# A change to a kernel

A Trainium2 kernel in raw Bass. Each change is traced through the code before it is run; then its result is given, and at the end why.

## The inputs

From the reference program:

~~~python
D_MODEL = 1024
BATCH = 1
SEQ = 256
DEPTH = 2
DEC_BATCH = 1
DEC_SEQ = 32
PAST_LEN = 128
CHUNK = 64
EPS = 1e-6
ROPE_THETA = 10000.0
NEG = -1e30
A_HEADS = 8
A_KV_HEADS = 2
A_GROUP = A_HEADS // A_KV_HEADS
A_HEAD_DIM = 64
WINDOW = 128
WIN_CHUNKS = WINDOW // CHUNK
A_SCALE = A_HEAD_DIM ** -0.5
B_HEADS = 8
B_NOPE = 64
B_ROPE = 32
B_V = 64
B_QK = B_NOPE + B_ROPE
Q_LORA = 256
KV_LORA = 128
B_SCALE = B_QK ** -0.5
Q_BLOCK = 128
MIX_WIDTH = A_HEADS * A_HEAD_DIM + B_HEADS * B_V
S0 = A_HEADS * A_HEAD_DIM
S1 = S0 + A_KV_HEADS * A_HEAD_DIM
S2 = S1 + A_KV_HEADS * A_HEAD_DIM
S3 = S2 + Q_LORA
S4 = S3 + KV_LORA
IN_WIDTH = S4 + B_ROPE
D_FF = 2816
N_EXPERTS = 8
TOP_K = 2
N_DENSE = (DEPTH + 1) // 2
N_MOE = DEPTH // 2
kernel_name = 'hybrid_swa_sink_mla_streaming_step'
~~~

The reference program's inputs, by name, type and shape:

~~~text
x_prompt: float32 [1, 256, 1024]
x_sample: float32 [1, 32, 1024]
cache_swa_k: float32 [2, 1, 128, 2, 64]
cache_swa_v: float32 [2, 1, 128, 2, 64]
cache_mla_ckv: float32 [2, 1, 128, 128]
cache_mla_krope: float32 [2, 1, 128, 32]
ln_attn: float32 [2, 1024]
w_in: float32 [2, 1024, 1184]
a_q_norm: float32 [2, 64]
a_k_norm: float32 [2, 64]
a_sinks: float32 [2, 8]
b_cq_norm: float32 [2, 256]
b_w_uq: float32 [2, 256, 768]
b_ckv_norm: float32 [2, 128]
b_w_ukv: float32 [2, 128, 1024]
b_qn_norm: float32 [2, 64]
b_qr_norm: float32 [2, 32]
b_kn_norm: float32 [2, 64]
b_kr_norm: float32 [2, 32]
w_o: float32 [2, 1024, 1024]
ln_ffn: float32 [2, 1024]
ffn_w_gate: float32 [1, 1024, 2816]
ffn_w_up: float32 [1, 1024, 2816]
ffn_w_down: float32 [1, 2816, 1024]
moe_router: float32 [1, 1024, 8]
moe_w_gate: float32 [1, 8, 1024, 2816]
moe_w_up: float32 [1, 8, 1024, 2816]
moe_w_down: float32 [1, 8, 2816, 1024]
~~~

## The kernel

This version passes the check below. Parts that the changes do not touch are left out, as marked.

~~~python
from contextlib import ExitStack
import concourse.bass as bass
from concourse import mybir
F32 = mybir.dt.float32
F32R = mybir.dt.float32r
I32 = mybir.dt.int32
U32 = mybir.dt.uint32
ALU = mybir.AluOpType
ACT = mybir.ActivationFunctionType
AX_X = mybir.AxisListType.X
P = 128
D = 1024
KD = D // P
SEQ, DEC = 256, 32
TOK = SEQ + DEC
ROWS = [P, P, DEC]
TOFF = [0, P, 2 * P]
CHUNK, WINDOW = 64, 128
HEADS, KVH, HD = 8, 2, 64
GRP = HEADS // KVH
NOPE, ROPE, VD, QK = 64, 32, 64, 96
# ... lines 22 to 26 left out
FT = DFF // P
NE = 8
DEPTH = 2
EPS = 1e-6
A_SCALE, B_SCALE = HD ** -0.5, QK ** -0.5
KEYS = 4
KOFF = [0, 128, 256, 384]
NKEY = 416
KROWS = [P, P, P, DEC]
KT_OF_TILE = [0, 1, 3]
KEYS_OF = [(0, 1), (0, 2), (2, 4)]
# ... lines 38 to 46 stand in the diff
DENSE_PAIRS, MOE_PAIRS = 3, 4
SLOT_W = 2048
ABSENT = 1000.0
CONST = {}
# ... lines 51 to 57 left out
GAIN = {}
# ... lines 59 to 63 left out
GAIN_W = _at
ITEMS = [("k", 2), ("k", 0), ("q", 0), ("k", 1), ("q", 1), ("q", 2), ("k", 3)]
# ... lines 66 to 75 left out
def weight_plan():
# ... lines 77 to 83 left out
            plan += DENSE
            plan += [None] * (-len(plan) % RING)
# ... lines 86 to 115 stand in the diff
    for l in range(DEPTH):
        jobs += [("h", l, t) for t in range(3)]
        jobs += [(kind, l, *n) for kind, *n in FRONT]
# ... lines 119 to 141 left out
def build(nc, a, out, consts):
# ... lines 143 to 145 left out
    for n, key in enumerate(plan):
# ... lines 147 to 152 left out
    before = {}
    for n, key in enumerate(plan):
# ... lines 155 to 159 left out
    for n, key in enumerate(plan):
        if key is not None and key not in DENSE:
            tally[n % RING] += 1
            used_at[key] = tally[n % RING]
    EXPERT = expert_plan()
    unit = {key: u for u, key in enumerate(EXPERT)}
# ... lines 166 to 169 left out
    with ExitStack() as ctx:
        def sb(name, shape, dt=F32):
            return ctx.enter_context(nc.sbuf_tensor(name, shape, dt))
        def sem(name):
            return ctx.enter_context(nc.semaphore(name))
        ring = sb("ring", [P, RING, SLOT_W])
        cst = sb("cst", [P, CONST_W])
        gains = sb("gains", [P, DEPTH, GAIN_W])
        ln_rows = sb("ln_rows", [4 * KD, P])
        ln_cols = sb("ln_cols", [P, 4 * KD])
        xres = sb("xres", [P, 3, D])
        ssx = sb("ssx", [P, 3])
        warm = sb("warm", [P, 1])
        rtx = sb("rtx", [P, 3])
        rsx = sb("rsx", [P, 3])
        kc, vc, ckvc, krc = (sb("cache_" + n, [P, DEPTH, w]) for n, w in (("k", KVH * HD), ("v", KVH * HD), ("ckv", KL), ("kr", ROPE)))
        wr = sb("wr", [P, KD, NE])
        yT = sb("yT", [P, 2, 2, TOK])
# ... lines 188 to 193 left out
        slab_w = (nc.sbuf_usable_end - slab_at) // 4 - 32
        sb("slab", [P, slab_w])
        def at(name, offset, shape, dt=F32):
            n = 1
            for s in shape[1:]:
                n *= s
            assert offset + n <= slab_w, (name, offset + n, slab_w)
            return nc.alloc_sbuf_tensor_at(name, shape, dt, offset=slab_at + 4 * offset)
        XN, HT = 0, 3 * D
        PHASE = HT + KD * TOK
        xn = at("xn", XN, [P, 3, D])
        hT = at("hT", HT, [P, KD, TOK])
        w_hi = [at(f"w_hi{i}", PHASE + 2 * SLOT_W * i, [P, SLOT_W], F32R) for i in range(MOE_PAIRS)]
        w_lo = [at(f"w_lo{i}", PHASE + 2 * SLOT_W * i + SLOT_W, [P, SLOT_W], F32R) for i in range(MOE_PAIRS)]
# ... lines 208 to 216 left out
        carve = Carve(PHASE)
# ... lines 218 to 240 left out
        qkb = carve("qkb", 2, HEADS * QK)
        vb = carve("vb", KEYS, HEADS * VD)
# ... lines 243 to 248 stand in the diff
        hT_lo = at("hT_lo", HT, [P, KD, TOK], F32R)
        sg = yT
# ... lines 251 to 280 stand in the diff
        loaded_c = sem("loaded_c")
        loaded_ln = sem("loaded_ln")
        loaded_g = [sem(f"loaded_g{l}") for l in range(DEPTH)]
# ... lines 284 to 294 left out
        xn_ready = sem("xn_ready")
# ... lines 296 to 309 left out
        stored = sem("stored")
        hi_ready = sem("hi_ready")
        lo_ready = sem("lo_ready")
        pair_used = sem("pair_used")
        tok_hi = sem("tok_hi")
        tok_ready = sem("tok_ready")
# ... lines 316 to 340 stand in the diff
        def G(name, l, rows=P):
            at, w = GAIN[name]
            return gains[0:rows, l, at:at + w]
        def pair(key, rows=P):
            p = jobs[key] % 4
            return ps[0:rows, 2 * p:2 * p + 2, :].rearrange("p a b -> p (a b)")
# ... lines 347 to 352 stand in the diff
            eng.wait_ge(bank_free[jobs[key] % 4], jobs[key] // 4 + 1)
        def wait_room(eng, key):
# ... lines 355 to 360 left out
        def norm_no(l, w, t):
            return 3 * (2 * l + w) + t + 1
        def bc(v, n):
            return v.unsqueeze(2).to_broadcast([v.shape[0], v.shape[1], n])
        def bh(v, n):
            return v.unsqueeze(1).to_broadcast([v.shape[0], n, v.shape[1]])
        ND = len(DENSE)
        unit_job = {}
        down_used = {}
        for n, key in enumerate(DENSE):
            if key[0] != "down":
                unit_job[n] = key
            elif key[2] == 5:
# ... lines 374 to 380 stand in the diff
            m = n - DENSE_PAIRS
            if m >= 0:
                if m in unit_job:
                    wait_full(eng, unit_job[m])
                else:
                    eng.wait_ge(pair_used, down_used[m])
        def dense_size(key):
# ... lines 388 to 394 stand in the diff
        @block.sync
        def _(sp):
            for t in range(2):
                sp.dma_start(xres[:, t, :], a["x_prompt"][0, t * P:(t + 1) * P, :]).then_inc(loaded_x, 16)
            sp.dma_start(xres[0:DEC, 2, :], a["x_sample"][0]).then_inc(loaded_x, 16)
            sp.dma_start(cst[:, :], consts).then_inc(loaded_c, 16)
            def source(key):
                kind = key[0]
# ... lines 403 to 425 left out
            for key in plan:
# ... lines 427 to 434 left out
                src, n, w = source(key)
                sp.dma_start(slot(key, n, w), src).then_inc(w_ready[slot_of[key]], 16)
                if key[0] == "uq":
                    if key[1]:
                        wait_full(sp, ("tz", KD - 1))
                    sp.dma_start(w_ukv, a["b_w_ukv"][key[1]]).then_inc(ukv_ready, 16)
            def load_unit(u, e):
# ... lines 442 to 452 stand in the diff
                slot_room(last_in_slot[u])
                load_unit(u, 0)
            def load_expert(j, e):
                after = sp.snap((e + 1) % NE)
                for u in range(RING, len(EXPERT) + RING):
                    sp.wait_ge(lo_ready, j * len(EXPERT) + (ND + u - RING + 1))
# ... lines 459 to 461 left out
            sp.wait_ge(plan_ready, 1)
            rounds = sp.value_load(nround[0:1, 0:1], min_val=1, max_val=ROUNDS)
            with sp.If(rounds > 1):
# ... lines 465 to 470 stand in the diff
            for l in range(DEPTH):
                pool.dma_start(kc[:, l, :], a["cache_swa_k"][l, 0].rearrange("s h d -> s (h d)")).then_inc(loaded_cache, 16)
# ... lines 473 to 478 stand in the diff
                if l == 1:
                    wait_out(pool, ("to", 0, 2))
                for name, (rc, rsn, w) in rot.items():
# ... lines 482 to 487 left out
                    pool.tensor_tensor(rsn[:, :, hw:w], ss[:, :, hw:w], bh(g[:, 0:hw], 2), ALU.mult).then_inc(rot_ready, 1)
                pool.wait_ge(rows_ready, 3 * l + 3)
                for t in range(3):
                    rows = ROWS[t]
# ... lines 492 to 495 left out
                    pool.dma_start(o_c, ckv[0:rows, t, :]).then_inc(stored, 16)
                    pool.dma_start(o_r, kr[0:rows, t, :]).then_inc(stored, 16)
                for t, o_k, o_v in ((1, out["k_p"], out["v_p"]), (2, out["k_s"], out["v_s"])):
# ... lines 499 to 512 stand in the diff
        def _(act):
            A = nc.scalar.activation
            act.dma_start(ln_rows[0:2 * KD, :], a["ln_attn"].rearrange("l (k p) -> (l k) p", p=P)).then_inc(loaded_ln, 16)
            act.dma_start(ln_rows[2 * KD:4 * KD, :], a["ln_ffn"].rearrange("l (k p) -> (l k) p", p=P)).then_inc(loaded_ln, 16)
            act.wait_ge(warm_set, 1)
            def split_hi(src, n, hi, size):
                A(hi[:, 0:size], src[:, 0:size], ACT.Copy).then_inc(hi_ready, 1)
# ... lines 520 to 524 left out
            def moe_hi_part(j, u, first=False):
                s = u % RING
                if first:
# ... lines 528 to 537 stand in the diff
                for t in range(3):
# ... lines 539 to 546 left out
                    A(xn[0:r, t, :], xres[0:r, t, :], ACT.Square, accum_out=ssx[0:r, t:t + 1]).then_inc(sumsq_x, 1)
                    act.wait_ge(sumsq_x, norm_no(l, w, t))
                    A(rtx[0:r, t:t + 1], ssx[0:r, t:t + 1], ACT.Sqrt, bias=C("eps", r), scale=1.0 / D).then_inc(root_x, 1)
            for l in range(DEPTH):
# ... lines 551 to 661 left out
                if l == 0:
# ... lines 663 to 682 left out
                    for n in range(DENSE_PAIRS, ND):
# ... lines 684 to 687 left out
                        if n == DENSE.index(("down", 0, 5)) + DENSE_PAIRS:
# ... lines 689 to 733 stand in the diff
            V = nc.vector
            steps = [0]
            V.memset(warm[:, :], 0.0).then_inc(warm_set, 1)
            def link(ins):
                steps[0] += 1
                ins.then_inc(dve_step, 1)
                dve.wait_ge(dve_step, steps[0])
            dve.wait_ge(ln_done, 1)
            V.tensor_copy(ln_cols[:, :], ps[:, 0, 0:4 * KD]).then_inc(ln_evac, 1)
# ... lines 743 to 749 left out
            def moe_lo_part(j, u, first=False):
                q = u % MOE_PAIRS
                done = ND + u + 1 if first else j * len(EXPERT) + (ND + u + 1)
# ... lines 753 to 783 left out
            for l in range(DEPTH):
# ... lines 785 to 854 left out
                for g in range(STEPS):
# ... lines 856 to 889 left out
                    if g >= 2:
# ... lines 891 to 894 left out
                        c0 = (typ == "b") * 512 + hg * 256
# ... lines 896 to 899 left out
                def add_rows(key, d):
# ... lines 901 to 903 left out
                    free(V.tensor_tensor(xres[0:DEC, 2, d * P:(d + 1) * P], xres[0:DEC, 2, d * P:(d + 1) * P],
                                         v[0:DEC, 2, :], ALU.add), key)
                for d in range(KD):
# ... lines 907 to 917 stand in the diff
                    elif d in SPLIT_AT:
                        moe_lo_part(0, SPLIT_AT.index(d), first=True)
                norm(l, 1)
                if l == 0:
                    for t in range(3):
                        c0, c1 = TOFF[t], TOFF[t] + ROWS[t]
                        dve.wait_ge(tok_hi, t + 1)
                        V.tensor_tensor(hT_lo[:, :, c0:c1], hT[:, :, c0:c1], hT_hi[:, :, c0:c1].bitcast(F32), ALU.subtract)\
                            .then_inc(tok_ready, 1)
# ... lines 927 to 933 left out
                        free(V.tensor_tensor(aa[:, b, :, :], sg[:, b, :, :], u, ALU.mult), ("up", i))
                    def act_low(i):
                        dve.wait_ge(dense_hi, i + 1)
                        V.tensor_tensor(aT_lo[:, 2 * i:2 * i + 2, :], aa[:, i % 2, :, :], aT_hi[:, 2 * i:2 * i + 2, :].bitcast(F32),
                                        ALU.subtract).then_inc(dense_act, 1)
                    for n in range(DENSE_PAIRS, ND):
# ... lines 940 to 943 left out
                        if n == DENSE.index(("down", 0, 5)) + DENSE_PAIRS:
                            for d in range(4):
                                add_rows(("tz", d), d)
# ... lines 947 to 956 stand in the diff
            lp = pair(("router",))
            V.tensor_copy(lg[:, 0:2, :], lp[:, 0:2 * NE].rearrange("p (t e) -> p t e", e=NE))
            free(V.tensor_copy(lg[0:DEC, 2, :], lp[0:DEC, 2 * NE:3 * NE]), ("router",))
# ... lines 960 to 994 left out
            link(V.tensor_scalar(cnt[0:1, 10:11], cnt[0:1, 8:9], 2 * SLOTS + 0.5, 1.0, ALU.is_gt, ALU.add))
            V.tensor_tensor(nround[:, :], cnt[0:1, 9:10], cnt[0:1, 10:11], ALU.add).then_inc(plan_ready, 1)
# ... lines 997 to 1065 stand in the diff
            tr = nc.tensor.transpose
            seen = set()
# ... lines 1068 to 1075 left out
            ident = C("ident")
# ... lines 1077 to 1323 left out
                          start=(u == 0), stop=(u == 2))
            full(ins, key)
# ... lines 1326 to 1432 stand in the diff
        "moe_w_up", "moe_w_down"]
_OUTS = [("y_p", (1, SEQ, D)), ("y_s", (1, DEC, D)), ("k_p", (DEPTH, 1, WINDOW, KVH, HD)), ("v_p", (DEPTH, 1, WINDOW, KVH, HD)),
         ("ckv_p", (DEPTH, 1, SEQ, KL)), ("kr_p", (DEPTH, 1, SEQ, ROPE)), ("k_s", (DEPTH, 1, DEC, KVH, HD)),
         ("v_s", (DEPTH, 1, DEC, KVH, HD)), ("ckv_s", (DEPTH, 1, DEC, KL)), ("kr_s", (DEPTH, 1, DEC, ROPE))]
def shape_constants():
    import numpy as np
    out = np.zeros((P, CONST_W), np.float32)
    def put(name, v):
        at, w = CONST[name]
        out[:, at:at + w] = v
# ... lines 1443 to 1447 left out
    for w, c_name, s_name in ((HD, "c64", "s64"), (ROPE, "c32", "s32")):
        half = w // 2
        inv = np.float32(10000.0) ** (-(np.arange(half, dtype=np.float32) / np.float32(half)))
        for tile in range(2):
            ang = (row + P * tile).astype(np.float32)[:, None] * inv[None, :]
            c, s = np.cos(ang), np.sin(ang)
            at = CONST[c_name][0] + tile * w
# ... lines 1455 to 1483 left out
~~~

## The check

Each version is built for the chip and then run in the instruction-level simulator with its race detector on. The run must end, and the outputs must be finite and agree with the reference within bounds. A version can fail by a data race, a semaphore race, a deadlock, NaN or inf, wrong values, a read of memory that it has not written, or a refusal by the build. The simulator fills memory that was never written with NaN and refuses most reads of bytes that still belong to an earlier tile. The race detector takes semaphore waits and drains, with what follows from them, as order. Queue order serves between TensorE's matmuls and transposes, except in the row-tile case below; on another engine it does not order a compute instruction's write after an earlier compute instruction's read, whatever the distance. It also counts as data races, when nothing orders them, two engines on one PSUM bank and 32-partition quadrant, reads included; two matmuls from different row tiles of one tiling mode into one bank and quadrant; and two Pool instructions in which different Q7 cores both read or both write the same 16 partitions, the cores being counted from each operand's start partition. A wait on an engine's compute instruction covers its earlier compute instructions. Most reads of SBUF or PSUM bytes last written under another tensor's name are refused, padding included.

## Change 1, to the kernel above

~~~diff
--- before.py
+++ after.py
@@ -38,9 +38,11 @@
 SLOTS = P
 ROUNDS = (TOK + SLOTS - 1) // SLOTS
 NJ = NE * ROUNDS
-CW = 512
+CW = 1024
 CHUNKS = (DFF + CW - 1) // CW
 WIDTH = [min(CW, DFF - CW * c) for c in range(CHUNKS)]
+KUNIT = [[2, 2, 2, 2], [2, 2, 2, 2], [2, 2, 1, 1]]
+SPARE = TOK + P
 DW = 2 * P
 DCH = DFF // DW
 RING = 6
@@ -86,30 +88,27 @@
     return plan
 def expert_plan():
     order = []
-    for c in range(CHUNKS + 2):
+    for c in range(CHUNKS + 1):
+        if c == 2:
+            order += [("down", 0, h) for h in range(4)]
         if c < CHUNKS:
-            order += [(m, c, h) for m in ("gate", "up") for h in range(2)]
-        if c >= 2:
-            order += [("down", c - 2, h) for h in range(2)]
-    return order
+            order += [(m, c, h) for m in ("gate", "up") for h in range(4)]
+    return order + [("down", c, h) for c in (1, 2) for h in range(4)]
 def moe_events():
     at = {key: u for u, key in enumerate(expert_plan())}
     ev = {}
-    def put(u, what, c=0):
-        ev.setdefault(u, []).append((what, c))
-    put(at["up", 0, 1] + MOE_PAIRS, "act", 0)
-    put(at["gate", 0, 1] + MOE_PAIRS, "scatter", 0)
-    put(at["gate", 0, 1] + MOE_PAIRS, "scatter", 1)
-    put(at["up", 0, 1] + MOE_PAIRS + 1, "scatter", 2)
-    for c in range(1, CHUNKS):
-        put(at["up", c, 1] + MOE_PAIRS, "act", c)
-        if c == 1:
-            put(at["up", 1, 1] + MOE_PAIRS, "slots")
-        put((at["up", 1, 1] if c == 1 else at["down", c - 2, 1]) + MOE_PAIRS, "turned", c - 1)
-    put(at["up", 2, 1] + MOE_PAIRS + 2, "picks")
-    put(at["down", CHUNKS - 3, 1] + MOE_PAIRS + 1, "tokens")
-    put(at["down", CHUNKS - 3, 1] + MOE_PAIRS + 1, "turned", CHUNKS - 1)
-    put(at["down", CHUNKS - 1, 1] + MOE_PAIRS, "output")
+    def put(key, what, c=0):
+        ev.setdefault(at[key] + MOE_PAIRS, []).append((what, c))
+    put(("gate", 0, 1), "picks")
+    for c in range(CHUNKS):
+        put(("gate", c, 3), "silu", c)
+        put(("up", c, 3), "act", c)
+    put(("up", 0, 3), "table")
+    put(("gate", 1, 1), "turned", 0)
+    put(("gate", 2, 1), "turned", 1)
+    put(("up", 2, 3), "tokens")
+    put(("down", 1, 1), "turned", 2)
+    put(("down", 2, 3), "output")
     return ev
 def psum_plan():
     jobs = []
@@ -243,6 +242,7 @@
         qTb = carve("qTb", HEADS, TOK)
         kTb = carve("kTb", HEADS, NKEY)
         mx, mm, nb, dsk, es, rsum, den, rden = (carve(n, 2, 4) for n in ("mx", "mm", "nb", "dsk", "es", "rsum", "den", "rden"))
+        attention_end = carve.at
         carve = Carve(PHASE + 2 * SLOT_W * DENSE_PAIRS)
         w_ukv = yT[:, :, :, :].rearrange("p a b c -> p (a b c)")[:, 0:HEADS * (NOPE + VD)]
         hT_hi = at("hT_hi", XN, [P, KD, TOK], F32R)
@@ -251,30 +251,35 @@
         aa = carve("aa", 2, 2, TOK)
         aT_hi = carve("aT_hi", FT, TOK, dt=F32R)
         aT_lo = carve("aT_lo", FT, TOK, dt=F32R)
-        xn_lo = at("xn_lo", XN, [P, 3, D], F32R)
         over = Carve(HT)
         xg_hi = over("xg_hi", KD, SLOTS, dt=F32R)
         xg_lo = over("xg_lo", KD, SLOTS, dt=F32R)
         assert over.at <= PHASE
         carve = Carve(PHASE + 2 * SLOT_W * MOE_PAIRS)
-        xn_hi = carve("xn_hi", 3, D, dt=F32R)
         lg, mx8, idf, oh1, oh2, member, goh, gtmp = (carve(n, 3, NE) for n in ("lg", "mx8", "idf", "oh1", "oh2", "member", "goh", "gtmp"))
         dlt = carve("dlt", 3, 4)
         gate = carve("gate", 3, NJ + 1)
         posn = carve("posn", 3, NJ)
         possel = carve("possel", 3, NJ + 1)
         cnt = carve("cnt", 16)
-        pick = carve("pick", 3, SLOTS, dt=F32R)
-        gcol = carve("gcol", 4)
-        gslot = carve("gslot", 1)
-        pickT = carve("pickT", TOK, dt=F32R)
-        xg = yT[:, :, :, :].rearrange("p a b c -> p (a b c)")[:, 0:KD * SLOTS].rearrange("p (k c) -> p k c", k=KD)
-        sgm = gains[:, :, :].rearrange("p l w -> p (l w)")[:, 0:2 * CW].rearrange("p (a b) -> p a b", a=2)
-        act_m = carve("act_m", 2, CW)
+        pcol = carve("pcol", 2)
+        prow = carve("prow", P)
+        pick = carve("pick", 3, SLOTS)
+        tag = carve("tag", 3, 3)
+        next_gate = carve("next_gate", 3)
+        slot_gate = carve("slot_gate", 1)
+        next_row = carve("next_row", 1, dt=U32)
+        slot_row = carve("slot_row", 1, dt=U32)
+        xr = carve("xr", D)
+        sgm = gains[:, :, :].rearrange("p l w -> p (l w)")[:, 0:CW]
+        xs = at("xs", carve.at, [P, 3, D])
+        act_m = carve("act_m", CW)
         am_hi = carve("am_hi", 2, CW // P, SLOTS, dt=F32R)
         am_lo = carve("am_lo", 2, CW // P, SLOTS, dt=F32R)
-        y_hi = carve("y_hi", D, dt=F32R)
-        y_lo = carve("y_lo", D, dt=F32R)
+        y_out = carve("y_out", D)
+        ln_wide = at("ln_wide", carve.at - D, [P, D])
+        spare = ln_wide
+        print("moe", carve.at, "slab", slab_w, "attention", attention_end)
         ps = ctx.enter_context(nc.psum_tensor("ps", [P, 8, 512], F32))
         warm_set = sem("warm_set")
         loaded_x = sem("loaded_x")
@@ -316,25 +321,32 @@
         dense_hi = sem("dense_hi")
         dense_act = sem("dense_act")
         pick_ready = sem("pick_ready")
-        gathered = sem("gathered")
-        xg_rows = sem("xg_rows")
+        table_full = sem("table_full")
+        table_out = sem("table_out")
+        gate_out = sem("gate_out")
+        row_moved = sem("row_moved")
+        spare_set = sem("spare_set")
+        spare_rows = sem("spare_rows")
+        scaled = sem("scaled")
+        rows_saved = sem("rows_saved")
+        wide_in = sem("wide_in")
+        xr_full = sem("xr_full")
+        xgT_full = sem("xgT_full")
         xg_high = sem("xg_high")
         xg_ready = sem("xg_ready")
-        gu_full = [sem("gu_full0"), sem("gu_full1")]
+        gate_full = sem("gate_full")
+        up_full = sem("up_full")
         silu_done = sem("silu_done")
-        gu_free = [sem("gu_free0"), sem("gu_free1")]
-        pickT_full = sem("pickT_full")
-        pickT_free = sem("pickT_free")
+        act_done = sem("act_done")
         aT_full = sem("aT_full")
         aT_high = sem("aT_high")
-        aT_free = sem("aT_free")
+        aT_out = sem("aT_out")
         y_full = sem("y_full")
-        y_high = sem("y_high")
-        y_free = sem("y_free")
-        sc_full = sem("sc_full")
-        sc_free = sem("sc_free")
-        last_full = sem("last_full")
-        moe_done = sem("moe_done")
+        y_taken = sem("y_taken")
+        y_added = sem("y_added")
+        all_added = sem("all_added")
+        xs_rows = nc.dram_tensor("xs_rows", (SPARE, D), F32, kind="Internal").ap()
+        sum_rows = nc.dram_tensor("sum_rows", (SPARE, D), F32, kind="Internal").ap()
         def C(name, rows=P):
             at, w = CONST[name]
             return cst[0:rows, at:at + w]
@@ -347,6 +359,8 @@
         def slot(key, n, w):
             s = slot_of[key]
             return ring[:, s, 0:n * w].rearrange("p (n w) -> p n w", n=n)
+        def wide(b, rows=P):
+            return ps[0:rows, b:b + 2, :].rearrange("p a b -> p (a b)")
         def wait_full(eng, key):
             eng.wait_ge(bank_full[jobs[key] % 4], jobs[key] // 4 + 1)
         def wait_out(eng, key):
@@ -374,7 +388,6 @@
                 unit_job[n] = ("dn", key[1], 1)
             else:
                 down_used[n] = 5 * key[1] + key[2] + 1
-        SC_BANKS = (0, 4, 4)
         SPLIT_AT = (2, 3, 5)
         DOWN_USED = 10
         def wait_pair(eng, n):
@@ -388,7 +401,20 @@
             return SLOT_W if key[0] != "down" or key[2] < 5 else SLOT_W // 2
         def moe_size(u):
             kind, c, h = EXPERT[u % len(EXPERT)]
-            return 4 * WIDTH[c] if kind != "down" else WIDTH[c] // P // 2 * D
+            return 2 * WIDTH[c] if kind != "down" else KUNIT[c][h] * D
+        unit_frees = {}
+        n_used = 0
+        for u, (kind, c, h) in enumerate(EXPERT):
+            if kind != "down" and h == 3:
+                unit_frees[u] = (gate_full if kind == "gate" else up_full, CHUNKS, c + 1, 0)
+            elif u == len(EXPERT) - 1:
+                unit_frees[u] = (y_full, 1, 1, 0)
+            else:
+                n_used += 1
+                unit_frees[u] = (pair_used, None, n_used, DOWN_USED)
+        unit_frees = {u: (s_, n_used if per is None else per, n, base) for u, (s_, per, n, base) in unit_frees.items()}
+        def in_use(ins, u):
+            ins.then_inc(unit_frees[u][0], 1)
         GAINS_IN = 16 * len(GAIN)
         CACHES_IN = 16 * (1 + 4 * DEPTH)
         block = ctx.enter_context(nc.Block())
@@ -442,11 +468,11 @@
                 kind, c, h = EXPERT[u]
                 s = u % RING
                 if kind != "down":
-                    n, wd = 4, WIDTH[c]
-                    src = a["moe_w_" + kind][0, bass.ds(e, 1)].rearrange("o (k p) n -> p (o k) n", p=P)[:, 4 * h:4 * h + 4, CW * c:CW * c + wd]
+                    n, wd = 2, WIDTH[c]
+                    src = a["moe_w_" + kind][0, bass.ds(e, 1)].rearrange("o (k p) n -> p (o k) n", p=P)[:, 2 * h:2 * h + 2, CW * c:CW * c + wd]
                 else:
-                    n, wd = WIDTH[c] // P // 2, D
-                    k0 = 4 * c + n * h
+                    n, wd = KUNIT[c][h], D
+                    k0 = CW // P * c + sum(KUNIT[c][0:h])
                     src = a["moe_w_down"][0].rearrange("e (k p) n -> p (e k) n", p=P)[:, bass.ds(e * FT + k0, n), :]
                 sp.dma_start(ring[:, s, 0:n * wd].rearrange("p (n w) -> p n w", n=n), src).then_inc(w_ready[s], 16)
             for u in range(RING):
@@ -465,6 +491,9 @@
                 with sp.Fori(1, rounds) as r:
                     with sp.Fori(0, NE) as e:
                         load_expert(r * NE + e, e)
+            sp.wait_ge(all_added, 1)
+            sp.dma_start(out["y_p"][0], sum_rows[0:SEQ, :]).then_inc(stored, 16)
+            sp.dma_start(out["y_s"][0], sum_rows[SEQ:TOK, :]).then_inc(stored, 16)
         @block.gpsimd
         def _(pool):
             pool.dma_start(wr[:, :, :], a["moe_router"][0].rearrange("(k p) e -> p k e", p=P)).then_inc(loaded_cache, 16)
@@ -473,6 +502,10 @@
                 pool.dma_start(vc[:, l, :], a["cache_swa_v"][l, 0].rearrange("s h d -> s (h d)")).then_inc(loaded_cache, 16)
                 pool.dma_start(ckvc[:, l, :], a["cache_mla_ckv"][l, 0]).then_inc(loaded_cache, 16)
                 pool.dma_start(krc[:, l, :], a["cache_mla_krope"][l, 0]).then_inc(loaded_cache, 16)
+            pool.memset(spare[:, :], 0.0).then_inc(spare_set, 1)
+            pool.wait_ge(spare_set, 1)
+            pool.dma_start(xs_rows[TOK:SPARE, :], spare[:, :]).then_inc(spare_rows, 16)
+            pool.dma_start(sum_rows[TOK:SPARE, :], spare[:, :]).then_inc(spare_rows, 16)
             pool.wait_ge(loaded_c, 16)
             for l in range(DEPTH):
                 pool.wait_ge(loaded_g[l], GAINS_IN)
@@ -499,14 +532,43 @@
                     rows = ROWS[t]
                     pool.dma_start(o_k[l, 0].rearrange("s h d -> s (h d)"), ka[0:rows, t, :]).then_inc(stored, 16)
                     pool.dma_start(o_v[l, 0].rearrange("s h d -> s (h d)"), v_sb[0:rows, t, :]).then_inc(stored, 16)
+            pool.dma_start(ln_wide[:, :], a["ln_ffn"][1:2, :].to_broadcast([P, D])).then_inc(wide_in, 16)
+            pool.wait_ge(wide_in, 16)
+            for t in range(3):
+                r = ROWS[t]
+                pool.wait_ge(xn_ready, norm_no(1, 1, t))
+                pool.dma_start(sum_rows[TOFF[t]:TOFF[t] + r, :], xres[0:r, t, :]).then_inc(rows_saved, 16)
+                pool.tensor_tensor(xs[0:r, t, :], xn[0:r, t, :], ln_wide[0:r, :], ALU.mult).then_inc(scaled, 1)
+            for t in range(3):
+                pool.wait_ge(scaled, t + 1)
+                pool.dma_start(xs_rows[TOFF[t]:TOFF[t] + ROWS[t], :], xs[0:ROWS[t], t, :]).then_inc(rows_saved, 16)
+            def fetch_rows():
+                pool.indirect_dma_start(xr[:, :], None, xs_rows, bass.IndirectOffsetOnAxis(next_row[:, 0:1], 0)).then_inc(xr_full, 16)
+            def move_rows():
+                pool.tensor_copy(slot_row[:, :], next_row[:, :])
+                pool.tensor_copy(slot_gate[:, :], next_gate[:, 0:1]).then_inc(row_moved, 1)
             pool.wait_ge(plan_ready, 1)
             rounds = pool.value_load(nround[0:1, 0:1], min_val=1, max_val=ROUNDS)
             surplus = [pool.snap(rounds * (NE * per_expert * 16) + 16 * (base_fills[s] + 1)) for s in range(MOE_PAIRS, RING)]
-            pool.wait_ge(moe_done, 3)
-            for t in range(2):
-                pool.dma_start(out["y_p"][0, t * P:(t + 1) * P, :], xres[:, t, :]).then_inc(stored, 16)
-            pool.dma_start(out["y_s"][0], xres[0:DEC, 2, :]).then_inc(stored, 16)
-            pool.wait_ge(stored, 16 * (DEPTH * 10 + 3))
+            pool.wait_ge(spare_rows, 32)
+            pool.wait_ge(rows_saved, 16 * 6)
+            pool.wait_ge(table_out, 1)
+            fetch_rows()
+            move_rows()
+            with pool.Fori(0, rounds) as r_:
+                with pool.Fori(0, NE) as e:
+                    j = pool.snap(r_ * NE + e)
+                    pool.wait_ge(table_out, j + 2)
+                    pool.wait_ge(xgT_full, j + 1)
+                    fetch_rows()
+                    pool.wait_ge(y_taken, j + 2)
+                    pool.indirect_dma_start(sum_rows, bass.IndirectOffsetOnAxis(slot_row[:, 0:1], 0), y_out[:, :], None,
+                                            compute_op=ALU.add).then_inc(y_added, 16)
+                    pool.wait_ge(y_added, 16 * j + 16)
+                    pool.wait_ge(xr_full, 16 * j + 32)
+                    move_rows()
+            pool.memset(spare[:, 0:1], 0.0).then_inc(all_added, 1)
+            pool.wait_ge(stored, 16 * (DEPTH * 10 + 2))
             for s, fills_ in zip(range(MOE_PAIRS, RING), surplus):
                 pool.wait_ge(w_ready[s], fills_)
         @block.scalar
@@ -528,10 +590,8 @@
                     act.wait_ge(w_ready[s], 16 * (base_fills[s] + u // RING + 1))
                 else:
                     act.wait_ge(w_ready[s], j * (16 * per_expert) + 16 * (base_fills[s] + u // RING + 1))
-                    if u - MOE_PAIRS < len(EXPERT) - 1:
-                        act.wait_ge(pair_used, j * (len(EXPERT) - 1) + (DOWN_USED + u - MOE_PAIRS + 1))
-                    else:
-                        act.wait_ge(y_full, j + 1)
+                    freed, per, n, base = unit_frees[u - MOE_PAIRS]
+                    act.wait_ge(freed, j * per + (base + n))
                 split_hi(ring[:, s, :], u, w_hi[u % MOE_PAIRS], moe_size(u))
             def norm(l, w):
                 A(warm[:, 0:1], warm[:, 0:1], ACT.Sqrt)
@@ -689,45 +749,42 @@
                             down_out(0)
                         dense_hi_part(n)
                     down_out(1)
-            for t in range(3):
-                act.wait_ge(xn_ready, norm_no(1, 1, t))
-                wait_full(act, ("hf", 1, t))
-                A(xn_hi[0:ROWS[t], t, :], xn[0:ROWS[t], t, :], ACT.Copy).then_inc(tok_hi, 1)
             act.wait_ge(pair_diff, 1)
             A(dlt[:, :, 1:2], dlt[:, :, 0:1], ACT.Exp).then_inc(pair_exp, 1)
             act.wait_ge(plan_ready, 1)
             rounds = act.value_load(nround[0:1, 0:1], min_val=1, max_val=ROUNDS)
             def tokens_high(count):
-                act.wait_ge(xg_rows, count)
-                A(xg_hi[:, :, :], xg[:, :, :], ACT.Copy).then_inc(xg_high, 1)
+                act.wait_ge(xgT_full, count)
+                A(xg_hi[:, :, :], wide(4).rearrange("p (k c) -> p k c", c=P), ACT.Copy).then_inc(xg_high, 1)
+            A(warm[:, 0:1], warm[:, 0:1], ACT.Copy).then_inc(y_taken, 1)
             tokens_high(1)
             with act.Fori(0, rounds) as r_:
                 with act.Fori(0, NE) as e:
                     j = act.snap(r_ * NE + e)
                     A(warm[:, 0:1], warm[:, 0:1], ACT.Silu)
                     def silu(c):
-                        q = c % 2
-                        act.wait_ge(gu_full[q], j * 3 + (c // 2 + 1))
-                        A(sgm[:, q, 0:WIDTH[c]], ps[:, 2 * (1 - q), 0:WIDTH[c]], ACT.Silu).then_inc(silu_done, 1)
+                        act.wait_ge(gate_full, j * CHUNKS + (c + 1))
+                        if c:
+                            act.wait_ge(act_done, j * CHUNKS + c)
+                        A(sgm[:, 0:WIDTH[c]], wide(0)[:, 0:WIDTH[c]], ACT.Silu).then_inc(silu_done, 1)
                     def chunk_high(c):
-                        b, w = c % 2, WIDTH[c] // P
+                        w = WIDTH[c] // P
                         act.wait_ge(aT_full, j * CHUNKS + (c + 1))
-                        A(am_hi[:, b, 0:w, :], ps[:, 5 if b == 0 else 4, 0:w * P].rearrange("p (k c) -> p k c", k=w),
-                          ACT.Copy).then_inc(aT_high, 1)
-                    def output_high():
-                        act.wait_ge(pickT_free, j + 1)
+                        A(am_hi[:, c % 2, 0:w, :], wide(4)[:, 0:w * P].rearrange("p (k c) -> p k c", k=w), ACT.Copy).then_inc(aT_high, 1)
+                    def output():
+                        act.wait_ge(row_moved, j + 1)
                         act.wait_ge(y_full, j + 1)
-                        A(y_hi[:, :], ps[:, 6:8, :].rearrange("p a c -> p (a c)"), ACT.Copy, scale=gslot[:, 0:1]).then_inc(y_high, 1)
+                        A(y_out[:, :], wide(6), ACT.Copy, scale=slot_gate[:, 0:1]).then_inc(y_taken, 1)
                     for u in range(MOE_PAIRS, len(EXPERT) + MOE_PAIRS):
                         for what, c in MOE_EVENTS.get(u, ()):
-                            if what == "act":
+                            if what == "silu":
                                 silu(c)
                             elif what == "turned":
                                 chunk_high(c)
                             elif what == "tokens":
                                 tokens_high(j + 2)
                             elif what == "output":
-                                output_high()
+                                output()
                         moe_hi_part(j, u)
         @block.vector
         def _(dve):
@@ -907,11 +964,14 @@
                     add_rows(("ty", l, d), d)
                     if l == 1 and d == 4:
                         dve.wait_ge(stored, 16 * 20)
-                        V.memset(y_hi[:, :].bitcast(F32), 0.0)
-                        V.memset(y_lo[:, :].bitcast(F32), 0.0)
-                        V.memset(pickT[:, :].bitcast(F32), 0.0).then_inc(y_free, 1)
-                        V.memset(possel[:, :, NJ:NJ + 1], -ABSENT)
+                        V.memset(possel[:, :, :], -ABSENT)
                         V.memset(lg[:, :, :], 0.0)
+                        V.memset(tag[:, :, 2:3], -ABSENT)
+                        link(V.tensor_tensor(prow[:, :], C("ident"), C("iota"), ALU.mult))
+                        link(V.reduce_sum(pcol[:, 0:1], prow[:, :], AX_X))
+                        for t in range(3):
+                            V.tensor_scalar(tag[:, t, 1:2], pcol[:, 0:1], float(TOFF[t]), None, ALU.add)
+                        V.tensor_scalar(pcol[:, 1:2], pcol[:, 0:1], float(TOK), None, ALU.add)
                         link(V.memset(gate[:, :, NJ:NJ + 1], 0.0))
                     if d in SPLIT_AT and l == 0:
                         dense_lo_part(SPLIT_AT.index(d))
@@ -947,10 +1007,6 @@
                         dense_lo_part(n)
                     for d in range(4, KD):
                         add_rows(("tz", d), d)
-            for t in range(3):
-                r = ROWS[t]
-                dve.wait_ge(tok_hi, 3 + t + 1)
-                V.tensor_tensor(xn_lo[0:r, t, :], xn[0:r, t, :], xn_hi[0:r, t, :].bitcast(F32), ALU.subtract).then_inc(tok_ready, 1)
             for u in range(3, MOE_PAIRS):
                 moe_lo_part(0, u, first=True)
             wait_full(dve, ("router",))
@@ -997,69 +1053,48 @@
             dve.wait_ge(plan_ready, 1)
             rounds = dve.value_load(nround[0:1, 0:1], min_val=1, max_val=ROUNDS)
             def picks(col):
-                for t in range(3):
-                    r = ROWS[t]
-                    V.tensor_copy(gcol[0:r, t:t + 1], gate[0:r, t, col])
-                for t in range(3):
-                    r = ROWS[t]
-                    ins = V.tensor_scalar(pick[0:r, t, :], C("iota", r), possel[0:r, t, col], None, ALU.is_equal)
-                ins.then_inc(pick_ready, 1)
-            def tokens(count):
-                dve.wait_ge(gathered, count)
-                c0 = KD * 3
-                V.tensor_tensor(xg[:, :, :], ps[:, 0:2, :].rearrange("p a (k c) -> p (a k) c", c=P),
-                                bc(ln_cols[:, c0:c0 + KD], SLOTS), ALU.mult).then_inc(xg_rows, 1)
+                V.tensor_copy(tag[:, :, 0:1], gate[:, :, col])
+                V.tensor_tensor(pick[:, :, :], bh(C("iota"), 3), possel[:, :, col].to_broadcast([P, 3, SLOTS]), ALU.is_equal)\
+                    .then_inc(pick_ready, 1)
+            def table(count):
+                dve.wait_ge(table_full, count)
+                V.tensor_copy(next_gate[:, :], ps[:, 4, 0:3]).then_inc(gate_out, 1)
+                dve.wait_ge(gate_out, count)
+                V.scalar_tensor_tensor(out=next_row[:, :], in0=next_gate[:, 2:3], scalar=pcol[:, 1:2], in1=next_gate[:, 1:2],
+                                       op0=ALU.add, op1=ALU.max).then_inc(table_out, 1)
+            def tokens_low(count):
                 dve.wait_ge(xg_high, count)
-                V.tensor_tensor(xg_lo[:, :, :], xg[:, :, :], xg_hi[:, :, :].bitcast(F32), ALU.subtract).then_inc(xg_ready, 1)
-            def add_tile(t, banks):
-                r = ROWS[t]
-                return V.tensor_tensor(xres[0:r, t, :], xres[0:r, t, :], ps[0:r, banks:banks + 2, :].rearrange("p a c -> p (a c)"), ALU.add)
+                V.tensor_tensor(xg_lo[:, :, :], wide(4).rearrange("p (k c) -> p k c", c=P), xg_hi[:, :, :].bitcast(F32), ALU.subtract)\
+                    .then_inc(xg_ready, 1)
             picks(slice(0, 1))
-            tokens(1)
+            table(1)
+            tokens_low(1)
             with dve.Fori(0, rounds) as r_:
                 with dve.Fori(0, NE) as e:
                     j = dve.snap(r_ * NE + e)
                     def activations(c):
-                        q = c % 2
                         dve.wait_ge(silu_done, j * CHUNKS + (c + 1))
-                        V.tensor_tensor(act_m[:, q, 0:WIDTH[c]], sgm[:, q, 0:WIDTH[c]], ps[:, 2 * (1 - q) + 1, 0:WIDTH[c]],
-                                        ALU.mult).then_inc(gu_free[q], 1)
+                        dve.wait_ge(up_full, j * CHUNKS + (c + 1))
+                        V.tensor_tensor(act_m[:, 0:WIDTH[c]], sgm[:, 0:WIDTH[c]], wide(2)[:, 0:WIDTH[c]], ALU.mult).then_inc(act_done, 1)
                     def chunk_low(c):
-                        b, w = c % 2, WIDTH[c] // P
+                        w = WIDTH[c] // P
                         dve.wait_ge(aT_high, j * CHUNKS + (c + 1))
-                        V.tensor_tensor(am_lo[:, b, 0:w, :], ps[:, 5 if b == 0 else 4, 0:w * P].rearrange("p (k c) -> p k c", k=w),
-                                        am_hi[:, b, 0:w, :].bitcast(F32), ALU.subtract).then_inc(aT_free, 1)
-                    def scatter(t):
-                        dve.wait_ge(sc_full, j * 3 + (t + 1))
-                        add_tile(t, SC_BANKS[t]).then_inc(sc_free, 1)
-                    def slots():
-                        dve.wait_ge(pickT_full, j + 1)
-                        V.tensor_copy(gslot[:, :], ps[:, 4, TOK:TOK + 1])
-                        V.tensor_copy(pickT[:, :], ps[:, 4, 0:TOK]).then_inc(pickT_free, 1)
-                    def output_low():
-                        dve.wait_ge(y_high, j + 1)
-                        V.scalar_tensor_tensor(out=y_lo[:, :], in0=ps[:, 6:8, :].rearrange("p a c -> p (a c)"), scalar=gslot[:, 0:1],
-                                               in1=y_hi[:, :].bitcast(F32), op0=ALU.mult, op1=ALU.subtract).then_inc(y_free, 1)
+                        V.tensor_tensor(am_lo[:, c % 2, 0:w, :], wide(4)[:, 0:w * P].rearrange("p (k c) -> p k c", k=w),
+                                        am_hi[:, c % 2, 0:w, :].bitcast(F32), ALU.subtract).then_inc(aT_out, 1)
                     for u in range(MOE_PAIRS, len(EXPERT) + MOE_PAIRS):
                         for what, c in MOE_EVENTS.get(u, ()):
                             if what == "act":
                                 activations(c)
                             elif what == "turned":
                                 chunk_low(c)
-                            elif what == "scatter":
-                                scatter(c)
-                            elif what == "slots":
-                                slots()
                             elif what == "picks":
                                 picks(bass.ds(j + 1, 1))
+                            elif what == "table":
+                                dve.wait_ge(row_moved, j + 1)
+                                table(j + 2)
                             elif what == "tokens":
-                                tokens(j + 2)
-                            elif what == "output":
-                                output_low()
+                                tokens_low(j + 2)
                         moe_lo_part(j, u)
-            for t in range(3):
-                dve.wait_ge(last_full, t + 1)
-                add_tile(t, SC_BANKS[t]).then_inc(moe_done, 1)
         @block.tensor
         def _(pe):
             mm_ = nc.tensor.matmul
@@ -1326,107 +1361,93 @@
             pe.wait_ge(plan_ready, 1)
             rounds = pe.value_load(nround[0:1, 0:1], min_val=1, max_val=ROUNDS)
             PARTS = ((0, 0), (0, 1), (1, 0))
-            def gather(count):
+            def table(count):
                 pe.wait_ge(pick_ready, count)
+                for t in range(3):
+                    ins = mm_(ps[:, 4, 0:3], pick[:, t, :], tag[:, t, :], start=(t == 0), stop=(t == 2))
+                ins.then_inc(table_full, 1)
+            def turn_rows(count):
+                pe.wait_ge(xr_full, 16 * count)
                 for k in range(KD):
-                    for t in range(3):
-                        for m, x in enumerate((xn_hi, xn_lo)):
-                            ins = mm_(ps[:, k // 4, (k % 4) * P:(k % 4 + 1) * P], x[0:ROWS[t], t, k * P:(k + 1) * P],
-                                      pick[0:ROWS[t], t, :], start=(t == 0 and m == 0), stop=(t == 2 and m == 1))
-                ins.then_inc(gathered, 1)
-            def scatter(t, done, first_inc=None):
-                for h in range(2):
-                    for m, y in enumerate((y_hi, y_lo)):
-                        ins = mm_(ps[0:ROWS[t], SC_BANKS[t] + h, :], pickT[:, TOFF[t]:TOFF[t] + ROWS[t]],
-                                  y[:, 512 * h:512 * h + 512], start=(m == 0), stop=(m == 1))
-                        if first_inc is not None and h == 0 and m == 0:
-                            ins.then_inc(first_inc, 1)
-                ins.then_inc(done, 1)
-            pe.wait_ge(tok_ready, 6)
-            gather(1)
+                    ins = tr(ps[:, 4 + k // 4, (k % 4) * P:(k % 4 + 1) * P], xr[:, k * P:(k + 1) * P], ident)
+                ins.then_inc(xgT_full, 1)
+            table(1)
+            pe.wait_ge(table_out, 1)
+            turn_rows(1)
             with pe.Fori(0, rounds) as r_:
                 with pe.Fori(0, NE) as e:
                     j = pe.snap(r_ * NE + e)
                     def wait_unit(u):
                         pe.wait_ge(lo_ready, j * len(EXPERT) + (ND + u + 1))
-                    def gate_up(c, parts=(0, 1)):
-                        q = c % 2
-                        if c >= 2:
-                            pe.wait_ge(gu_free[q], j * 3 + c // 2)
-                        for m in parts:
-                            for k in range(KD):
-                                u = unit[("gate", "up")[m], c, k // 4]
-                                if k % 4 == 0:
-                                    wait_unit(u)
-                                w = [x[u % MOE_PAIRS][:, 0:4 * WIDTH[c]].rearrange("p (k c) -> p k c", k=4) for x in (w_hi, w_lo)]
+                    def project(kind, c, h):
+                        u, wd = unit[kind, c, h], WIDTH[c]
+                        b = 0 if kind == "gate" else 2
+                        wait_unit(u)
+                        w = [x[u % MOE_PAIRS][:, 0:2 * wd].rearrange("p (k c) -> p k c", k=2) for x in (w_hi, w_lo)]
+                        for k in (2 * h, 2 * h + 1):
+                            for c0 in range(0, wd, 512):
+                                c1 = min(c0 + 512, wd)
                                 for n, (wp, xp) in enumerate(PARTS):
-                                    ins = mm_(ps[:, 2 * (1 - q) + m, 0:WIDTH[c]], (xg_hi, xg_lo)[xp][:, k, :], w[wp][:, k % 4, :],
+                                    ins = mm_(ps[:, b + c0 // 512, 0:c1 - c0], (xg_hi, xg_lo)[xp][:, k, :], w[wp][:, k % 2, c0:c1],
                                               start=(k == 0 and n == 0), stop=(k == KD - 1 and n == 2))
-                                if k % 4 == 3 and not (m == 1 and k == KD - 1):
-                                    ins.then_inc(pair_used, 1)
-                        if 1 in parts:
-                            ins.then_inc(gu_full[q], 1)
+                        in_use(ins, u)
                     def turn_chunk(c):
-                        b, w = c % 2, WIDTH[c] // P
-                        pe.wait_ge(gu_free[b], j * 3 + (c // 2 + 1))
-                        if c == 1:
-                            pe.wait_ge(pickT_free, j + 1)
-                        if c >= 2:
-                            pe.wait_ge(aT_free, j * CHUNKS + (c - 1))
+                        pe.wait_ge(act_done, j * CHUNKS + (c + 1))
+                        w = WIDTH[c] // P
                         for k in range(w):
-                            ins = tr(ps[:, 5 if b == 0 else 4, k * P:(k + 1) * P], act_m[:, b, k * P:(k + 1) * P], ident)
+                            ins = tr(ps[:, 4 + k // 4, (k % 4) * P:(k % 4 + 1) * P], act_m[:, k * P:(k + 1) * P], ident)
                         ins.then_inc(aT_full, 1)
-                    def down(c):
-                        b, n = c % 2, WIDTH[c] // P // 2
-                        pe.wait_ge(aT_free, j * CHUNKS + (c + 1))
-                        for k in range(2 * n):
-                            u = unit["down", c, k // n]
-                            if k % n == 0:
-                                wait_unit(u)
-                            w = [x[u % MOE_PAIRS][:, 0:n * D].rearrange("p (k c) -> p k c", k=n) for x in (w_hi, w_lo)]
-                            first, last = (c == 0 and k == 0), (c == CHUNKS - 1 and k == 2 * n - 1)
-                            for h in range(2):
+                    def down(c, h):
+                        u, n = unit["down", c, h], KUNIT[c][h]
+                        k0 = sum(KUNIT[c][0:h])
+                        wait_unit(u)
+                        w = [x[u % MOE_PAIRS][:, 0:n * D].rearrange("p (k c) -> p k c", k=n) for x in (w_hi, w_lo)]
+                        first, last = c == 0 and h == 0, u == len(EXPERT) - 1
+                        for k in range(n):
+                            for half in range(2):
                                 for i, (wp, xp) in enumerate(PARTS):
-                                    ins = mm_(ps[:, 6 + h, :], (am_hi, am_lo)[xp][:, b, k, :], w[wp][:, k % n, 512 * h:512 * h + 512],
-                                              start=(first and i == 0), stop=(last and i == 2))
-                                    if c + 2 < CHUNKS and k == 0 and h == 0 and i == 0:
-                                        ins.then_inc(pair_used, 1)
-                            if k % n == n - 1:
-                                ins.then_inc(y_full if last else pair_used, 1)
+                                    ins = mm_(ps[:, 6 + half, :], (am_hi, am_lo)[xp][:, c % 2, k0 + k, :],
+                                              w[wp][:, k, 512 * half:512 * half + 512],
+                                              start=(first and k == 0 and i == 0), stop=(last and k == n - 1 and i == 2))
+                        in_use(ins, u)
                     pe.wait_ge(xg_ready, j + 1)
-                    gate_up(0, (0,))
-                    pe.wait_ge(y_free, j + 1)
-                    scatter(0, sc_full)
-                    scatter(1, sc_full)
-                    gate_up(0, (1,))
-                    pe.wait_ge(sc_free, j * 3 + 2)
-                    scatter(2, sc_full, pair_used)
-                    gate_up(1)
-                    pe.wait_ge(sc_free, j * 3 + 3)
-                    for t in range(3):
-                        ins = tr(ps[:, 4, TOFF[t]:TOFF[t] + ROWS[t]], pick[0:ROWS[t], t, :].bitcast(F32), ident[0:ROWS[t], 0:ROWS[t]])
-                        if t == 0:
-                            ins.then_inc(pair_used, 1)
-                    for t in range(3):
-                        ins = mm_(ps[:, 4, TOK:TOK + 1], pick[0:ROWS[t], t, :].bitcast(F32), gcol[0:ROWS[t], t:t + 1],
-                                  start=(t == 0), stop=(t == 2))
-                    ins.then_inc(pickT_full, 1)
+                    for h in range(4):
+                        project("gate", 0, h)
+                    for h in range(4):
+                        project("up", 0, h)
+                    table(j + 2)
+                    pe.wait_ge(silu_done, j * CHUNKS + 1)
+                    project("gate", 1, 0)
+                    project("gate", 1, 1)
+                    pe.wait_ge(table_out, j + 2)
                     turn_chunk(0)
-                    for c in range(2, CHUNKS):
-                        gate_up(c)
-                        down(c - 2)
-                        turn_chunk(c - 1)
-                    pe.wait_ge(gu_free[1], j * 3 + 3)
-                    gather(j + 2)
-                    turn_chunk(CHUNKS - 1)
-                    down(CHUNKS - 2)
-                    down(CHUNKS - 1)
-            pe.wait_ge(y_free, rounds * NE + 1)
-            pe.wait_ge(xg_ready, rounds * NE + 1)
-            for t in range(3):
-                if t == 2:
-                    pe.wait_ge(moe_done, 2)
-                scatter(t, last_full)
+                    project("gate", 1, 2)
+                    project("gate", 1, 3)
+                    for h in range(4):
+                        project("up", 1, h)
+                    pe.wait_ge(aT_out, j * CHUNKS + 1)
+                    pe.wait_ge(y_taken, j + 1)
+                    for h in range(4):
+                        down(0, h)
+                    pe.wait_ge(silu_done, j * CHUNKS + 2)
+                    project("gate", 2, 0)
+                    project("gate", 2, 1)
+                    turn_chunk(1)
+                    project("gate", 2, 2)
+                    project("gate", 2, 3)
+                    for h in range(4):
+                        project("up", 2, h)
+                    pe.wait_ge(aT_out, j * CHUNKS + 2)
+                    turn_rows(j + 2)
+                    down(1, 0)
+                    down(1, 1)
+                    pe.wait_ge(xg_ready, j + 2)
+                    turn_chunk(2)
+                    down(1, 2)
+                    down(1, 3)
+                    pe.wait_ge(aT_out, j * CHUNKS + 3)
+                    for h in range(4):
+                        down(2, h)
 _INS = ["x_prompt", "x_sample", "cache_swa_k", "cache_swa_v", "cache_mla_ckv", "cache_mla_krope", "ln_attn", "w_in",
         "a_q_norm", "a_k_norm", "a_sinks", "b_cq_norm", "b_w_uq", "b_ckv_norm", "b_w_ukv", "b_qn_norm", "b_qr_norm",
         "b_kn_norm", "b_kr_norm", "w_o", "ln_ffn", "ffn_w_gate", "ffn_w_up", "ffn_w_down", "moe_router", "moe_w_gate",
~~~

### Trace

1. The hunks, in order.
 - Constants: CW 512→1024, CHUNKS 6→3, WIDTH 1024/1024/768, new KUNIT and SPARE = 416.
 - `expert_plan` and `moe_events`: new unit order and event places.
 - Carving: `xn_hi/xn_lo/pickT/y_hi/y_lo` go; `pcol, prow, pick, tag, next_gate, next_row, slot_row, slot_gate, xr, xs, act_m, y_out, ln_wide` come. `spare = ln_wide`.
 - Semaphores: gather/scatter set replaced; DRAM `xs_rows`, `sum_rows` added.
 - `wide(b)`, `unit_frees`, `in_use`, `moe_size`; SP loader shapes and final output DMAs.
 - Pool: spare memset and DMAs, row scaling, indirect fetch, accumulating scatter.
 - ACT, DVE, PE expert loops rewritten over bank pairs 0, 2, 4, 6.

2. Units. Gate 0 is u 0–3, up 0 4–7, gate 1 8–11, up 1 12–15, down 0 16–19, gate 2 20–23, up 2 24–27, down 1 28–31, down 2 32–35. That makes 36, as before (6·4 + 6·2), a multiple of 6 slots and 4 pairs, so `per_expert` keeps its value. Sizes are 2·1024 or 2·768, and KUNIT·1024 ≤ 2048. Down chunk 2 starts at k 16 and ends at 22 = FT. PE uses the units in this order.

3. Does `unit_frees` count correctly? Units that increment `pair_used` number 36 − 6 − 1 = 29. Unit 0 gives base 10 + 1; expert j adds 29j. Units 3, 11 and 23 use `gate_full`, 7, 15 and 27 `up_full`, 35 `y_full`. `in_use(ins, u)` increments the same semaphore once. Closed.

4. Deadlock by hand, j = 0.
 - DVE does picks(1) at u=5; PE reaches table(2) after unit 7. ACT silu(0) at u=7 needs unit 3. DVE at u=11 takes act 0, then table(2), with `row_moved` 1 already given.
 - PE units 8 and 9 need lo parts made at u=8, 9; then `table_out` 2, then turn_chunk(0). ACT and DVE take it at u=13.
 - act 1 at u=19 needs unit 15; lo 16–18 precede it. Turn 1 follows unit 21 and is taken at u=25. silu(2) at u=27 needs unit 23; act 2 at u=31 needs unit 27.
 - turn_rows(2) needs `xr_full` 32 from Pool's fetch, which needs `table_out` 2 and `xgT_full` 1. Tokens are at u=31, turn 2 follows unit 29 and is taken at u=33, output at u=39.
 - For a middle trip, y_taken j+1 comes from output j−1, which ACT passed before. The last trip uses column NJ at most, within `NJ + 1`. No cycle.

5. PSUM. Banks 0–1 are rewritten after `silu_done`, banks 2–3 after `act_done` through turn_chunk. Bank 4's table is read before `table_out`, its turned chunks before `aT_out`, its tokens before `xg_ready`. Banks 6–7 wait `y_taken`. ACT and DVE reads of pair 4 are chained by `xg_high` and `aT_high`. The Trainium skill's PSUM page counts simultaneous access by bank and quadrant; these waits keep them apart.

6. SBUF inside the loop. `act_m` for chunk c+1 follows chunk_low(c), which follows `aT_full`. `xr` is refilled after `xgT_full`. `next_row` is overwritten after `row_moved`; the first fetch might still read its offsets, but DVE also waits `table_full` 2, and PE had waited `xr_full` 16. `slot_row` reaches the scatter through `row_moved`, ACT's output and `y_taken`; its reuse waits `y_added`. Closed.

7. Table arithmetic. A filled slot gives −1000 + 288 + p < 0, so max takes the token row. An empty one gives 288 + p ≤ 415 < 416, unique in the DMA. Spare rows are zeroed under both DRAM names and waited by `spare_rows` 32. The sums in `rows_saved` (96) precede any accumulate. Rows 32–127 of tile 2 in `gate` are filled in lines left out, beyond the memset; nothing is concluded there.

8. Space. MoE words after PHASE + 16384: routing tiles 442, through `slot_row` 971, `xr` to 1995, `act_m` to 3019, `am_hi` to 5067, `am_lo` to 7115, `y_out` to 8139. The end is PHASE + 24523 without padding. The dense phase ends at 12288 + 1152 + 6336 + 6336 = PHASE + 26112, so the new carve is within a size that already fits (taking Carve as packing without padding).

9. What shares bytes with `ln_wide`/`spare`? It starts at `carve.at - D`, covering PHASE + 23499 to 24523 without padding. `aT_lo` covers PHASE + 19776 to 26112. So spare lies inside `aT_lo`, counted without padding from FT column 12 to 16 ((23499 − 19776)/288 = 12.9, (24523 − 19776)/288 = 16.5). DVE writes those in layer 0 through `V.tensor_tensor(aT_lo[:, 2 * i:2 * i + 2, :], ...)` for i = 6, 7, 8.

10. Is the early use of spare ended before then? The use is `pool.memset(spare[:, :], 0.0)`, then two DMAs that read it: `pool.dma_start(xs_rows[TOK:SPARE, :], spare[:, :]).then_inc(spare_rows, 16)` and its `sum_rows` twin. The memset is waited by `spare_set` and is followed by Pool's `rot_ready` increments. The DMAs signal their end by `spare_rows`. The one wait is `pool.wait_ge(spare_rows, 32)`, after `plan_ready`, which comes after the whole of layer 1's attention. No printed wait on DVE before `act_low` names it.

11. Could another completion stand in? Cache loads on Pool are issued before the spare DMAs, so `loaded_cache` proves nothing. The `stored` DMAs come later on Pool's queue; the printed DVE wait for them, 16·20, sits at l = 1. A layer 0 wait may stand in lines left out, but it would be on `stored`. The skill's DMA page gives the author the completion semaphore as the order and says placing two DMAs on one queue is no substitute; its strongly ordered increment concerns earlier writes by that SDMA engine. So the DMA read of spare and the `aT_lo` write remain unordered. In time the DMAs end long before, so values are likely right; the detector judges order, not time.

12. The second use of `ln_wide`: its DMA write at layer 1 follows `rows_ready` 6, which depends on dense output, hence after PE's `aT_lo` reads. Its overlap with attention buffers depends on `attention_end`, in lines left out. Pool's reads of it precede `y_out` through `scaled`, `rows_saved` and the fetch. `xs` under `act_m` and `am_hi` is likewise drained by `rows_saved`.

13. Weighing. The loop's counts, banks and row moves close. The fault with printed support is the pair of spare DMAs reading bytes that layer 0's `aT_lo` overwrites, with `spare_rows` waited only much later. It is met before any MoE work. The forecast is a data race; the doubt is whether an unseen wait on a later Pool DMA is taken as covering the earlier ones.

Verdict before the run: it fails with a data race (chance of passing: 38 in 100).

### Result

The version failed with a data race.

~~~text
RaceCondition: Single-core race (core 0)
READ(warm) without proper synchronization with prior op WRITE(warm) which is Activation instruction #381, but this READ is only synchronized with Activation instructions through #380.
Prior Instruction I-1726 : ACT Activation out=[dt.float32@warm_set:[[1, 128], [1, 1]]] in=[dt.float32@warm_set:[[1, 128], [1, 1]], 0, 1, 0] func=ActivationFunctionType.Copy  update:S[y_taken]++1
Current Instruction I-1739 : ACT Activation out=[dt.float32@warm_set:[[1, 128], [1, 1]]] in=[dt.float32@warm_set:[[1, 128], [1, 1]], 0, 1, 0] func=ActivationFunctionType.Silu 
~~~

## Trying a fix

No step of the trace found this. The message names a read of `warm` by ACT's Silu, I-1739, against the write of `warm` by the Copy I-1726, which is Activation #381; the read is ordered only through #380. Change 1 added that Copy, `A(warm[:, 0:1], warm[:, 0:1], ACT.Copy).then_inc(y_taken, 1)`, to give `y_taken` its first count. Next, `tokens_high(1)` waits `xgT_full` 1, which does not depend on the Copy, and the loop's first Silu reads `warm`. Queue order on ACT does not settle a read after a write. ACT needs a wait on the Copy's own completion before the Silu. Once before the loop is enough: later Silu writes are covered when ACT waits `act_done`, which follows `silu_done`. No other printed `warm` access shows the slip.

~~~diff
--- before.py
+++ after.py
@@ -758,4 +758,5 @@
                 A(xg_hi[:, :, :], wide(4).rearrange("p (k c) -> p k c", c=P), ACT.Copy).then_inc(xg_high, 1)
             A(warm[:, 0:1], warm[:, 0:1], ACT.Copy).then_inc(y_taken, 1)
+            act.wait_ge(y_taken, 1)
             tokens_high(1)
             with act.Fori(0, rounds) as r_:
~~~

The Copy is the first increment of `y_taken`, so the wait for 1 is met by it alone and covers its write before any Silu. Later increments come from `output` on ACT, after the wait, so neither a semaphore race nor a deadlock follows; counts and space stay. A second fault may still show: padded rows of `gate` rest on left-out lines, and the expert loop may not have run far yet. Its printed waits close, so passing is favoured. Chance of passing: 75 in 100.

The patched version stopped with an error in the simulator.

~~~text
RuntimeError: Attempt to update semaphore #148 stored but it's being used by a software dma
~~~

### A second try, on top of the first

The first cause was right, its fault is gone, and another that it hid shows. The message says that `stored` is updated while a software DMA uses it. Pool's DMAs, whose descriptors the Pool cores make, increment `stored`: six `ckv` and `kr` stores and four `k` and `v` stores a layer, 20 in all. Change 1 moved the final output to SP, `sp.dma_start(out["y_p"][0], sum_rows[0:SEQ, :]).then_inc(stored, 16)` and its `y_s` twin, whose descriptors come from hardware; before, Pool issued them. The two SP DMAs need a semaphore of their own, and Pool's last wait must ask 20 counts of 16 from `stored` and 32 from the new one. Keeping the output on SP respects the change. Every other semaphore in the printed lines that a DMA increments is kept to one issuing engine.

~~~diff
--- before.py
+++ after.py
@@ -346,4 +346,5 @@
         y_added = sem("y_added")
         all_added = sem("all_added")
+        y_saved = sem("y_saved")
         xs_rows = nc.dram_tensor("xs_rows", (SPARE, D), F32, kind="Internal").ap()
         sum_rows = nc.dram_tensor("sum_rows", (SPARE, D), F32, kind="Internal").ap()
@@ -493,6 +494,6 @@
                         load_expert(r * NE + e, e)
             sp.wait_ge(all_added, 1)
-            sp.dma_start(out["y_p"][0], sum_rows[0:SEQ, :]).then_inc(stored, 16)
-            sp.dma_start(out["y_s"][0], sum_rows[SEQ:TOK, :]).then_inc(stored, 16)
+            sp.dma_start(out["y_p"][0], sum_rows[0:SEQ, :]).then_inc(y_saved, 16)
+            sp.dma_start(out["y_s"][0], sum_rows[SEQ:TOK, :]).then_inc(y_saved, 16)
         @block.gpsimd
         def _(pool):
@@ -569,5 +570,6 @@
                     move_rows()
             pool.memset(spare[:, 0:1], 0.0).then_inc(all_added, 1)
-            pool.wait_ge(stored, 16 * (DEPTH * 10 + 2))
+            pool.wait_ge(stored, 16 * (DEPTH * 10))
+            pool.wait_ge(y_saved, 32)
             for s, fills_ in zip(range(MOE_PAIRS, RING), surplus):
                 pool.wait_ge(w_ready[s], fills_)
~~~

`stored` now counts only Pool's 20 stores, so the wait for 320 is met, and 32 on `y_saved` means that both SP outputs have landed. SP issues them after `all_added`, which follows the last `y_added` wait, so no deadlock comes. The cost is one more semaphore. The message arose at the final output, so the expert loop has likely run through without a race. What remains is a wrong value, likely only from padded rows in left-out lines. Chance of passing: 86 in 100.

The patched version passed the check.

The pass confirms both cures: no race on `warm`, and `y_saved` keeps SP's output DMAs apart from Pool's `stored`. It was not run on a chip. `act.wait_ge(y_taken, 1)` makes ScalarE wait for the Copy before `tokens_high(1)`; placed after that call, it would still stand before the Silu. That place was not tried. The first try's "ACT needs a wait on the Copy's own completion" is stricter than the rule: a wait on a later ScalarE instruction, such as one for `xg_high` 1, would cover the Copy too. No part of the change is given up.

## Why change 1 failed

The deciding rule is the check's: order comes from waits, and queue order on ScalarE does not order this read after the write. The Silu line is old. In the kernel before the change, the last printed write of `warm` before the loop was the Sqrt in `norm`, whose ScalarE calls stand in left-out lines, followed there by `act.wait_ge(sumsq_x, norm_no(l, w, t))` on a later ScalarE instruction, which covers it.

In printed lines `warm` only feeds table-warming activations and the Copy that gives `y_taken` its first count, so a stale read would change no output: checker only. The Trainium skill's VectorE page does report stale reads where one instruction reads what the one before it on the same engine wrote, a ScalarE accumulator output used as the next scale included, and it names a semaphore among the cures.

The second fault falls under a rule of the simulator: a semaphore in use by a software DMA takes no update of another kind, here from SP's hardware path. Before the change, all printed increments of `stored` came from Pool's DMAs. With `y_saved`, SP's DMAs no longer increment `stored`, so the patch meets the simulator's rule, and Pool's last waits cover the same DMAs as the single wait did; whether a chip would have met a fault here is not shown.

The trace in hindsight. The forecast was right, but by a wrong cause. Step 13 decided it on the `spare` DMAs; no step examined the new Copy on `warm`. Step 1 lists the final output DMAs on SP, but no step compared their semaphore with Pool's stores.

Step 11, "remain unordered": the check raised no fault there, and the patched version passed with these `spare` lines unchanged. What orders the two, if anything, is not printed. The step also passes over a rule: within one queue of one DMA engine, a later packet's write comes after an earlier packet's read, so a left-out wait on a later Pool DMA may cover the reads of `spare`. Step 13, "met before any MoE work", is false: the reported pair lies at the entry of the expert loop.

The counts of steps 2 to 4, 8 and 9 recount right, those of the MoE carve only without padding: 36 units, 29 increments, an end at PHASE + 24523 without padding, and `aT_lo` from PHASE + 19776 to 26112. Steps 7 and 12 rested partly on left-out lines. Step 1 lists `pick` and `act_m` among the tiles that come; both stood in the old carving, and only their dtype or shape changed. The doubt about `spare` is settled for the checker at most; no chip run is shown.

To carry over. When an added instruction writes a scratch tile such as `warm`, even only to give an initial semaphore increment, look for the next accesses to that tile, those on the same engine included, and for a wait between them that covers the new write. When a DMA moves between Pool and an engine whose descriptors come from hardware, check which other DMAs increment its semaphore.
